# Linear attention stage: the decayed-query products move from the Vector engine to GpSimd, with new ScalarE waits guarding the shared factor buffers

A Trainium2 kernel in raw Bass, reviewed for correctness before it was run.

## The reference

~~~python
import jax
import jax.numpy as jnp
from jax import lax
import numpy as np
D_MODEL = 1024
BATCH = 1
SEQ = 128
DEPTH = 1
DEC_BATCH = 1
DEC_SEQ = 1024
PAST_LEN = 128
GRID_W = 64
MIX_W = D_MODEL
GLA_WIDTH = 512
GLA_HEADS = 4
GLA_DK = 64
GLA_DV = 128
GLA_LORA = 16
GLA_GATE_NORM = 16.0
GLA_CHUNK = 64
SWA_WIDTH = 512
SWA_HEAD_DIM = 64
SWA_HEADS = 8
SWA_KV_HEADS = 2
SWA_GROUP = 4
WINDOW = 128
ATTN_BLOCK = 128
ROPE_BASE = 10000.0
N_EXPERTS = 64
TOP_K = 8
N_EXPERT_GROUPS = 8
TOPK_GROUPS = 4
EXPERT_FF = 128
SHARED_FF = 256
ROUTED_SCALE = 2.5
EPS = 1e-6
IN_SIZES = (256, 256, 512, 512, 32, 512, 128, 128)
IN_COLS = 2336
kernel_name = "hybrid_gla_swa_moe_diffusion_step"
def rms_norm(x, g):
    xf = x.astype(jnp.float32)
    y = xf * lax.rsqrt(jnp.mean(xf * xf, axis=-1, keepdims=True) + EPS)
    return (y * g.astype(jnp.float32)).astype(x.dtype)
def adaln_params(cond, w_ada, b_ada):
    mod = jax.nn.silu(cond) @ w_ada + b_ada
    return [m[:, None, :] for m in jnp.split(mod, 6, axis=-1)]
def modulate(xn, shift, scale):
    return xn * (1 + scale) + shift
def split_cols(h):
    offs = np.cumsum(IN_SIZES)[:-1].tolist()
    return jnp.split(h, offs, axis=-1)
def axial_rope(x):
    t = x.shape[1]
    rows = t // GRID_W
    row = jnp.repeat(jnp.arange(rows), GRID_W)
    col = jnp.tile(jnp.arange(GRID_W), rows)
    half = SWA_HEAD_DIM // 2
    quarter = half // 2
    inv_freq = ROPE_BASE ** (-jnp.arange(quarter, dtype=jnp.float32) / quarter)
    def rot(xa, pos):
        ang = pos.astype(jnp.float32)[:, None] * inv_freq[None, :]
        cos = jnp.cos(ang)[None, :, None, :]
        sin = jnp.sin(ang)[None, :, None, :]
        x1, x2 = xa[..., :quarter], xa[..., quarter:]
        return jnp.concatenate([x1 * cos - x2 * sin, x1 * sin + x2 * cos], axis=-1)
    xf = x.astype(jnp.float32)
    out = jnp.concatenate([rot(xf[..., :half], row), rot(xf[..., half:], col)], axis=-1)
    return out.astype(x.dtype)
def sink_softmax(scores, sink, mask=None):
    if mask is not None:
        scores = jnp.where(mask, scores, -jnp.inf)
    m = jnp.maximum(jnp.max(scores, axis=-1, keepdims=True), sink)
    p = jnp.exp(scores - m)
    return p / (jnp.sum(p, axis=-1, keepdims=True) + jnp.exp(sink - m))
def gla_chunked(q, k, v, log_a, s0):
    b, t, h, dk = q.shape
    dv = v.shape[-1]
    n = t // GLA_CHUNK
    def to_chunks(z):
        return z.astype(jnp.float32).reshape(b, n, GLA_CHUNK, h, z.shape[-1]).transpose(1, 0, 3, 2, 4)
    causal = jnp.tril(jnp.ones((GLA_CHUNK, GLA_CHUNK), dtype=bool))
    def step(s, inp):
        qc, kc, vc, ac = inp
        cum = jnp.cumsum(ac, axis=2)
        o_inter = jnp.einsum('bhtk,bhkv->bhtv', qc * jnp.exp(cum), s)
        diff = cum[:, :, :, None, :] - cum[:, :, None, :, :]
        decay = jnp.exp(jnp.where(causal[None, None, :, :, None], diff, -jnp.inf))
        att = jnp.einsum('bhtk,bhsk,bhtsk->bhts', qc, kc, decay)
        o_intra = jnp.einsum('bhts,bhsv->bhtv', att, vc)
        last = cum[:, :, -1:, :]
        s_new = jnp.exp(last[:, :, 0, :, None]) * s + jnp.einsum(
            'bhsk,bhsv->bhkv', kc * jnp.exp(last - cum), vc)
        return s_new, o_inter + o_intra
    s_fin, o = lax.scan(step, s0.astype(jnp.float32),
                        (to_chunks(q), to_chunks(k), to_chunks(v), to_chunks(log_a)))
    o = o.transpose(1, 0, 3, 2, 4).reshape(b, t, h, dv)
    return o, s_fin
def gla_branch(q, k, v, g, lora, s0_f, s0_b, wa_f, ba_f, wa_b, ba_b, norm_g):
    b, t, _ = q.shape
    q = q.reshape(b, t, GLA_HEADS, GLA_DK) * (GLA_DK ** -0.5)
    k = k.reshape(b, t, GLA_HEADS, GLA_DK)
    v = v.reshape(b, t, GLA_HEADS, GLA_DV)
    lora_f, lora_b = jnp.split(lora, 2, axis=-1)
    def log_gate(z, wa, ba):
        pre = (z @ wa + ba).astype(jnp.float32)
        return (jax.nn.log_sigmoid(pre) / GLA_GATE_NORM).reshape(b, t, GLA_HEADS, GLA_DK)
    la_f = log_gate(lora_f, wa_f, ba_f)
    la_b = log_gate(lora_b, wa_b, ba_b)
    o_f, s_f = gla_chunked(q, k, v, la_f, s0_f)
    flip = lambda z: jnp.flip(z, axis=1)
    o_b, s_b = gla_chunked(flip(q), flip(k), flip(v), flip(la_b), s0_b)
    o = rms_norm(o_f + flip(o_b), norm_g)
    gate = jax.nn.silu(g.reshape(b, t, GLA_HEADS, GLA_DV).astype(jnp.float32))
    out = (o * gate).reshape(b, t, GLA_WIDTH).astype(g.dtype)
    return out, s_f.astype(v.dtype), s_b.astype(v.dtype)
def context_attention(q, k, v, sink):
    b, t = q.shape[:2]
    nb = t // ATTN_BLOCK
    qb = q.reshape(b, nb, ATTN_BLOCK, SWA_KV_HEADS, SWA_GROUP, SWA_HEAD_DIM).transpose(1, 0, 2, 3, 4, 5)
    sink_b = sink.astype(jnp.float32).reshape(SWA_KV_HEADS, SWA_GROUP)[None, :, :, None, None]
    scale = SWA_HEAD_DIM ** -0.5
    def one_block(qi):
        s = jnp.einsum('bqkgd,bskd->bkgqs', qi, k, preferred_element_type=jnp.float32) * scale
        p = sink_softmax(s, sink_b)
        return jnp.einsum('bkgqs,bskd->bqkgd', p.astype(v.dtype), v)
    o = lax.map(one_block, qb)
    return o.transpose(1, 0, 2, 3, 4, 5).reshape(b, t, SWA_WIDTH)
def latent_attention(q, k, v, k_ctx, v_ctx, sink):
    b, t = q.shape[:2]
    nb = t // ATTN_BLOCK
    lc = k_ctx.shape[1]
    qb = q.reshape(b, nb, ATTN_BLOCK, SWA_KV_HEADS, SWA_GROUP, SWA_HEAD_DIM)
    pad = ((0, 0), (ATTN_BLOCK, ATTN_BLOCK), (0, 0), (0, 0))
    kb = jnp.pad(k, pad).reshape(b, nb + 2, ATTN_BLOCK, SWA_KV_HEADS, SWA_HEAD_DIM)
    vb = jnp.pad(v, pad).reshape(b, nb + 2, ATTN_BLOCK, SWA_KV_HEADS, SWA_HEAD_DIM)
    kwin = jnp.concatenate([kb[:, :-2], kb[:, 1:-1], kb[:, 2:]], axis=2)
    vwin = jnp.concatenate([vb[:, :-2], vb[:, 1:-1], vb[:, 2:]], axis=2)
    blk = jnp.arange(nb)
    t_abs = blk[:, None] * ATTN_BLOCK + jnp.arange(ATTN_BLOCK)[None, :]
    s_abs = blk[:, None] * ATTN_BLOCK - ATTN_BLOCK + jnp.arange(3 * ATTN_BLOCK)[None, :]
    band = ((jnp.abs(t_abs[:, :, None] - s_abs[:, None, :]) <= WINDOW)
            & (s_abs[:, None, :] >= 0) & (s_abs[:, None, :] < t))
    mask = jnp.concatenate([jnp.ones((nb, ATTN_BLOCK, lc), dtype=bool), band], axis=-1)
    mask = mask[None, :, None, None, :, :]
    scale = SWA_HEAD_DIM ** -0.5
    s_ctx = jnp.einsum('bnqkgd,bskd->bnkgqs', qb, k_ctx, preferred_element_type=jnp.float32)
    s_band = jnp.einsum('bnqkgd,bnskd->bnkgqs', qb, kwin, preferred_element_type=jnp.float32)
    scores = jnp.concatenate([s_ctx, s_band], axis=-1) * scale
    sink_b = sink.astype(jnp.float32).reshape(SWA_KV_HEADS, SWA_GROUP)[None, None, :, :, None, None]
    p = sink_softmax(scores, sink_b, mask).astype(v.dtype)
    o = (jnp.einsum('bnkgqs,bskd->bnqkgd', p[..., :lc], v_ctx)
         + jnp.einsum('bnkgqs,bnskd->bnqkgd', p[..., lc:], vwin))
    return o.reshape(b, t, SWA_WIDTH)
def moe(x, router_w, router_bias, wg, wu, wd, swg, swu, swd):
    b, t, d = x.shape
    xt = x.reshape(b * t, d)
    scores = jax.nn.sigmoid((xt @ router_w).astype(jnp.float32))
    sel = scores + router_bias.astype(jnp.float32)
    grouped = sel.reshape(b * t, N_EXPERT_GROUPS, N_EXPERTS // N_EXPERT_GROUPS)
    group_score = jnp.sum(lax.top_k(grouped, 2)[0], axis=-1)
    _, top_groups = lax.top_k(group_score, TOPK_GROUPS)
    gmask = jnp.any(top_groups[..., None] == jnp.arange(N_EXPERT_GROUPS), axis=-2)
    emask = jnp.repeat(gmask, N_EXPERTS // N_EXPERT_GROUPS, axis=-1)
    _, idx = lax.top_k(jnp.where(emask, sel, -jnp.inf), TOP_K)
    w = jnp.take_along_axis(scores, idx, axis=-1)
    w = w / jnp.sum(w, axis=-1, keepdims=True) * ROUTED_SCALE
    gates = jnp.sum((idx[..., None] == jnp.arange(N_EXPERTS)).astype(jnp.float32) * w[..., None], axis=-2)
    h = jax.nn.silu(jnp.einsum('td,edf->tef', xt, wg)) * jnp.einsum('td,edf->tef', xt, wu)
    routed = jnp.einsum('tef,efd->td', h * gates[..., None].astype(h.dtype), wd)
    shared = (jax.nn.silu(xt @ swg) * (xt @ swu)) @ swd
    return (routed + shared).reshape(b, t, d)
def setup_inputs(seed: int = 0) -> dict:
    key = jax.random.key(seed)
    ks = jax.random.split(key, 32)
    L, D = DEPTH, D_MODEL
    def nrm(k, shape, scale):
        return jax.random.normal(k, shape, jnp.float32) * scale
    return {
        "x_prompt": nrm(ks[0], (BATCH, SEQ, D), 1.0),
        "x_sample": nrm(ks[1], (DEC_BATCH, DEC_SEQ, D), 1.0),
        "c": nrm(ks[2], (DEC_BATCH, D), 1.0),
        "cache_swa_k": nrm(ks[3], (DEC_BATCH, L, PAST_LEN, SWA_KV_HEADS, SWA_HEAD_DIM), 1.0),
        "cache_swa_v": nrm(ks[4], (DEC_BATCH, L, PAST_LEN, SWA_KV_HEADS, SWA_HEAD_DIM), 1.0),
        "state_gla_fwd": nrm(ks[5], (DEC_BATCH, L, GLA_HEADS, GLA_DK, GLA_DV), 0.5),
        "state_gla_bwd": nrm(ks[6], (DEC_BATCH, L, GLA_HEADS, GLA_DK, GLA_DV), 0.5),
        "c_ctx": nrm(ks[7], (D,), 1.0),
        "w_ada": nrm(ks[8], (L, D, 6 * D), 0.5 * D ** -0.5),
        "b_ada": nrm(ks[9], (L, 6 * D), 0.02),
        "norm_attn_g": 1.0 + nrm(ks[10], (L, D), 0.05),
        "norm_ffn_g": 1.0 + nrm(ks[11], (L, D), 0.05),
        "w_in": nrm(ks[12], (L, D, IN_COLS), D ** -0.5),
        "gla_wa_f": nrm(ks[13], (L, GLA_LORA, GLA_HEADS * GLA_DK), GLA_LORA ** -0.5),
        "gla_ba_f": nrm(ks[14], (L, GLA_HEADS * GLA_DK), 0.1),
        "gla_wa_b": nrm(ks[15], (L, GLA_LORA, GLA_HEADS * GLA_DK), GLA_LORA ** -0.5),
        "gla_ba_b": nrm(ks[16], (L, GLA_HEADS * GLA_DK), 0.1),
        "gla_norm_g": 1.0 + nrm(ks[17], (L, GLA_DV), 0.05),
        "swa_sink": nrm(ks[18], (L, SWA_HEADS), 0.5),
        "w_out": nrm(ks[19], (L, MIX_W, D), MIX_W ** -0.5),
        "router_w": nrm(ks[20], (L, D, N_EXPERTS), D ** -0.5),
        "router_bias": nrm(ks[21], (L, N_EXPERTS), 0.01),
        "exp_w_gate": nrm(ks[22], (L, N_EXPERTS, D, EXPERT_FF), D ** -0.5),
        "exp_w_up": nrm(ks[23], (L, N_EXPERTS, D, EXPERT_FF), D ** -0.5),
        "exp_w_down": nrm(ks[24], (L, N_EXPERTS, EXPERT_FF, D), EXPERT_FF ** -0.5),
        "sh_w_gate": nrm(ks[25], (L, D, SHARED_FF), D ** -0.5),
        "sh_w_up": nrm(ks[26], (L, D, SHARED_FF), D ** -0.5),
        "sh_w_down": nrm(ks[27], (L, SHARED_FF, D), SHARED_FF ** -0.5),
        "final_norm_g": 1.0 + nrm(ks[28], (D,), 0.05),
    }
def reference(x_prompt, x_sample, c, cache_swa_k, cache_swa_v, state_gla_fwd, state_gla_bwd,
              c_ctx, w_ada, b_ada, norm_attn_g, norm_ffn_g, w_in, gla_wa_f, gla_ba_f,
              gla_wa_b, gla_ba_b, gla_norm_g, swa_sink, w_out, router_w, router_bias,
              exp_w_gate, exp_w_up, exp_w_down, sh_w_gate, sh_w_up, sh_w_down, final_norm_g):
    xc = x_prompt
    xl = x_sample
    new_k, new_v, new_sf, new_sb = [], [], [], []
    for l in range(DEPTH):
        gla_p = (gla_wa_f[l], gla_ba_f[l], gla_wa_b[l], gla_ba_b[l], gla_norm_g[l])
        moe_p = (router_w[l], router_bias[l], exp_w_gate[l], exp_w_up[l], exp_w_down[l],
                 sh_w_gate[l], sh_w_up[l], sh_w_down[l])
        b, t, _ = xc.shape
        sh1, sc1, g1, sh2, sc2, g2 = adaln_params(c_ctx[None, :], w_ada[l], b_ada[l])
        h = modulate(rms_norm(xc, norm_attn_g[l]), sh1, sc1)
        q_g, k_g, v_g, g_g, lora, q_s, k_s, v_s = split_cols(h @ w_in[l])
        s_zero = jnp.zeros((b, GLA_HEADS, GLA_DK, GLA_DV), jnp.float32)
        gla_out, s_f, s_b = gla_branch(q_g, k_g, v_g, g_g, lora, s_zero, s_zero, *gla_p)
        kc = k_s.reshape(b, t, SWA_KV_HEADS, SWA_HEAD_DIM)
        vc = v_s.reshape(b, t, SWA_KV_HEADS, SWA_HEAD_DIM)
        attn_out = context_attention(q_s.reshape(b, t, SWA_HEADS, SWA_HEAD_DIM), kc, vc, swa_sink[l])
        xc = xc + g1 * (jnp.concatenate([gla_out, attn_out], axis=-1) @ w_out[l])
        xc = xc + g2 * moe(modulate(rms_norm(xc, norm_ffn_g[l]), sh2, sc2), *moe_p)
        new_k.append(kc)
        new_v.append(vc)
        new_sf.append(s_f)
        new_sb.append(s_b)
        b, t, _ = xl.shape
        sh1, sc1, g1, sh2, sc2, g2 = adaln_params(c, w_ada[l], b_ada[l])
        h = modulate(rms_norm(xl, norm_attn_g[l]), sh1, sc1)
        q_g, k_g, v_g, g_g, lora, q_s, k_s, v_s = split_cols(h @ w_in[l])
        gla_out, _, _ = gla_branch(q_g, k_g, v_g, g_g, lora,
                                   state_gla_fwd[:, l], state_gla_bwd[:, l], *gla_p)
        ql = axial_rope(q_s.reshape(b, t, SWA_HEADS, SWA_HEAD_DIM))
        kl = axial_rope(k_s.reshape(b, t, SWA_KV_HEADS, SWA_HEAD_DIM))
        vl = v_s.reshape(b, t, SWA_KV_HEADS, SWA_HEAD_DIM)
        attn_out = latent_attention(ql, kl, vl, cache_swa_k[:, l], cache_swa_v[:, l], swa_sink[l])
        xl = xl + g1 * (jnp.concatenate([gla_out, attn_out], axis=-1) @ w_out[l])
        xl = xl + g2 * moe(modulate(rms_norm(xl, norm_ffn_g[l]), sh2, sc2), *moe_p)
    y_prompt = rms_norm(xc, final_norm_g)
    y_sample = rms_norm(xl, final_norm_g)
    new_cache_swa_k = jnp.stack(new_k, axis=1)
    new_cache_swa_v = jnp.stack(new_v, axis=1)
    new_state_gla_fwd = jnp.stack(new_sf, axis=1)
    new_state_gla_bwd = jnp.stack(new_sb, axis=1)
    return (y_prompt, y_sample, new_cache_swa_k, new_cache_swa_v, new_state_gla_fwd, new_state_gla_bwd)
_drawn_inputs = setup_inputs
def setup_inputs(seed=0):
    import zlib
    import numpy as np
    out = dict(_drawn_inputs(seed))
    spreads = {}
    factors = {'state_gla_fwd': 8.0, 'state_gla_bwd': 8.0, 'gla_norm_g': 2.678, 'swa_sink': 8.0}
    for name, (base, spread) in spreads.items():
        noise = np.random.default_rng([zlib.crc32(name.encode()), seed]).standard_normal(out[name].shape)
        drawn = base * np.exp(spread * noise) if base else spread * noise
        out[name] = jnp.asarray(drawn.astype(out[name].dtype))
    for name, factor in factors.items():
        out[name] = (out[name] * factor).astype(out[name].dtype)
    return out
~~~

## The kernel before

This version passed the check below.

Parts that the change does not touch are left out, as marked.

~~~python
from contextlib import ExitStack
import concourse.bass as bass
from concourse import mybir
F32 = mybir.dt.float32
BF16 = mybir.dt.bfloat16
I32 = mybir.dt.int32
ALU = mybir.AluOpType
ACT = mybir.ActivationFunctionType
AX = mybir.AxisListType
P = 128
D = 1024
KD = D // P
NT = 9
T = NT * P
EPS = 1e-6
HEADS = 4
DK, DV = 64, 128
FF = 128
FS = 256
NE = 64
TOPK = 8
C_QK, C_VG, C_GG, C_LORA, C_QS, C_KV = (0, 512), (512, 512), (1024, 512), (1536, 32), (1568, 512), (2080, 256)
V_CTX, V_C, V_NA, V_NF, V_BADA, V_BAF, V_BAB, V_ROWS = 0, 8, 16, 24, 32, 80, 82, 84
def cond_of(t):
    return 0 if t == 0 else 1
def project(nc, dram, keep):
    with ExitStack() as ctx:
        def sb(name, shape, dt=F32):
            return ctx.enter_context(nc.sbuf_tensor(name, shape, dt))
        def sem(name):
            return nc.alloc_semaphore(name)
        RING = 3
# ... lines 33 to 37 left out
        NX = 3
# ... lines 39 to 45 left out
        psA = ctx.enter_context(nc.psum_tensor("psA", [P, 512], F32))
        psT = ctx.enter_context(nc.psum_tensor("psT", [P, 2, D], F32))
        NB = 3
        psP = ctx.enter_context(nc.psum_tensor("psP", [P, NB, 512], F32))
# ... lines 50 to 81 left out
        def dest(kind, m, t):
            if kind == "qk":
                return keep["qkT"][:, m, t * 384:(t + 1) * 384]
            if kind == "lora":
                return keep["loraT"][:, t * 384:(t + 1) * 384]
# ... lines 87 to 124 left out
        def _(pe):
# ... lines 126 to 152 left out
            TURNED_BEFORE = {0: range(5), 1: (5, 6), 2: (7, 8)}
# ... lines 154 to 279 left out
def linear_attention(nc, dram, keep):
    with ExitStack() as ctx:
        def sb(name, shape, dt=F32):
            return ctx.enter_context(nc.sbuf_tensor(name, shape, dt))
        def ps(name, shape):
            return ctx.enter_context(nc.psum_tensor(name, shape, F32))
        def sem(name):
            return nc.alloc_semaphore(name)
        G = 3
        W = G * P
        NG = NT // G
        UNITS = [(g, m) for g in range(NG) for m in range(4)]
        NU = len(UNITS)
        CAP = 80.0 * 16.0
# ... lines 294 to 303 left out
        cum = sb("cum", [P, 2, W])
        fac = [sb(f"fac{i}", [P, 7, W]) for i in range(2)]
        (F64, F32L, F16, FQD, FKD, FQI, FKS) = range(7)
        pr = [sb(f"pr{i}", [P, 4, W]) for i in range(2)]
        kz = [sb(f"kz{i}", [P, 3, W]) for i in range(4)]
        ksT = [sb(f"ksT{i}", [P, W]) for i in range(2)]
        ks = [sb(f"ks{i}", [P, G, P]) for i in range(2)]
        qi12 = sb("qi", [P, 2, T])
        qi = [qi12[:, 0, :], qi12[:, 1, :], keep["qkT"][:, 0, :], keep["qkT"][:, 1, :]]
        elast = sb("elast", [P, 4, NT])
        AT = [sb(f"AT{m}", [P, G, 2, P]) for m in range(4)]
        S = sb("S", [P, 4, NT, P])
# ... lines 316 to 328 left out
        pre_done, pre_read, soft_done, la_done, cum_done, dif_done = (
            sem("pre_done"), sem("pre_read"), sem("soft_done"), sem("la_done"), sem("cum_done"), sem("dif_done"))
        nba_done, key_done, qi_done = sem("nba_done"), sem("key_done"), sem("qi_done")
        act_step, dve_step = sem("gla_act_step"), sem("gla_dve_step")
        fac_done, prod_done = sem("fac_done"), sem("prod_done")
        score_done, kst_done, at_done, ks_done = sem("score_done"), sem("kst_done"), sem("at_done"), sem("ks_done")
        delta_done, s_done, pv_done, intra_done = sem("delta_done"), sem("s_done"), sem("pv_done"), sem("intra_done")
# ... lines 336 to 339 left out
            v = ap.rearrange("p (n h b) -> p n h b", h=2, b=b)
            return v[:, :, 0, :], v[:, :, 1, :]
        def sides(ap, b, m):
            lo, hi = halves(ap, b)
            return (hi, lo) if m < 2 else (lo, hi)
        block = ctx.enter_context(nc.Block())
        @block.sync
        def _(sp):
            sp.wait_ge(zeroed, 1)
            for strip in range(4):
                sp.dma_start(wab[32 * strip:32 * strip + 16, 0:256], dram["gla_wa_f"]).then_inc(const_in, 16)
                sp.dma_start(wab[32 * strip + 16:32 * strip + 32, 256:512], dram["gla_wa_b"]).then_inc(const_in, 16)
            sp.dma_start(mask[:], dram["gla_mask"]).then_inc(const_in, 16)
            sp.dma_start(normg[:], dram["gla_norm_g"].to_broadcast([P, P])).then_inc(const_in, 16)
            sp.dma_start(S0[:, 0:2, :], dram["state_f"].rearrange("(m p) v -> p m v", p=P)).then_inc(const_in, 16)
            sp.dma_start(S0[:, 2:4, :], dram["state_b"].rearrange("(m p) v -> p m v", p=P)).then_inc(const_in, 16)
            sp.wait_ge(s_done, 4)
            sp.dma_start(dram["new_f"].rearrange("(m p) v -> p m v", p=P), S[:, 0:2, 0, :]).then_inc(state_out, 16)
            sp.dma_start(dram["new_b"].rearrange("(m p) v -> p m v", p=P), S[:, 2:4, 0, :]).then_inc(state_out, 16)
            sp.wait_ge(state_out, 32)
        @block.tensor
        def _(pe):
            def pre(u):
                g, m = UNITS[u]
                if u >= 1:
                    pe.wait_ge(pre_read, u)
                else:
                    pe.wait_ge(const_in, 192)
                pe.matmul(ps_pre[:, 0:W], wab[:, m * P:(m + 1) * P], keep["loraT"][:, g * W:(g + 1) * W],
                          start=True, stop=True).then_inc(pre_done, 1)
            def scores(u):
                g, m = UNITS[u]
                b = u % 2
                pe.wait_ge(prod_done, u + 1)
                if u >= 2:
                    pe.wait_ge(at_done, u - 1)
                z = kz[m]
                heads = (slice(0, DK), slice(DK, 2 * DK))
                for i in range(G):
                    tile = slice(i * P, (i + 1) * P)
                    outs = [sides(ps_a[b][:, h, tile], 16, m) for h in range(2)]
                    for h, rows in enumerate(heads):
                        pe.matmul(outs[h][1], z[rows, 0, tile], sides(pr[b][rows, 3, tile], 16, m)[1], start=True, stop=True)
                    for h, rows in enumerate(heads):
                        pe.matmul(outs[h][0], z[rows, 1, tile], sides(pr[b][rows, 3, tile], 16, m)[0], start=True, stop=False)
                    for h, rows in enumerate(heads):
                        pe.matmul(outs[h][0], z[rows, 2, tile], sides(pr[b][rows, 2, tile], 16, m)[0], start=False, stop=True)
                for lv, size in ((1, 32), (0, 64)):
                    for i in range(G):
                        tile = slice(i * P, (i + 1) * P)
                        for n in range(P // (2 * size)):
                            lo = slice(2 * size * n, 2 * size * n + size)
                            hi = slice(2 * size * n + size, 2 * size * (n + 1))
                            q, k = (hi, lo) if m < 2 else (lo, hi)
                            for h, rows in enumerate(heads):
                                w = pr[b][rows, lv, tile]
                                last = pe.matmul(ps_a[b][:, h, tile][k, q], w[:, k], w[:, q], start=True, stop=True)
                last.then_inc(score_done, 1)
            def turn_keys(u):
                b = u % 2
                pe.wait_ge(key_done, u + 1)
                if u >= 1:
                    pe.wait_ge(ks_done, u)
                for i in range(G):
                    last = pe.transpose(ps_t[:, i * P:(i + 1) * P], ksT[b][:, i * P:(i + 1) * P], keep["ident"][:])
                last.then_inc(kst_done, 1)
            def delta(u):
                g, m = UNITS[u]
                pe.wait_ge(ks_done, u + 1)
                if u >= 1:
                    pe.wait_ge(s_done, u)
                for i in range(G):
                    for h in range(2):
                        head = 2 * (m % 2) + h
                        last = pe.matmul(ps_d[DK * h:DK * h + DK, i * P:(i + 1) * P], ks[u % 2][:, i, DK * h:DK * h + DK],
                                         keep["vg"][:, g * G + i, head * DV:(head + 1) * DV], start=True, stop=True)
                last.then_inc(delta_done, 1)
            def intra(g):
                pe.wait_ge(at_done, 4 * g + 4)
                for i in range(G):
                    t = g * G + i
                    if t >= 1:
                        pe.wait_ge(intra_done, t)
                    for head in range(HEADS):
                        for d in range(2):
                            last = pe.matmul(ps_o[:, head * DV:(head + 1) * DV], AT[2 * d + head // 2][:, i, head % 2, :],
                                             keep["vg"][:, t, head * DV:(head + 1) * DV], start=(d == 0), stop=(d == 1))
                    last.then_inc(pv_done, 1)
            pre(0)
            pre(1)
            pre(2)
            for u in range(NU + 1):
                if u < NU:
                    scores(u)
                    turn_keys(u)
                if u + 3 < NU:
                    pre(u + 3)
                if u >= 1:
                    delta(u - 1)
                    if UNITS[u - 1][1] == 3:
                        intra(UNITS[u - 1][0])
            for n, t in enumerate(range(1, NT)):
                pe.wait_ge(rec_done, 29)
                pe.wait_ge(qi_done, NU)
                if n >= 2:
                    pe.wait_ge(osum_done, n - 1)
                for half in range(2):
                    for d in range(2):
                        m = 2 * d + half
                        edge = t == (1, NT - 1)[d]
                        for h in range(2):
                            rows = slice(DK * h, DK * h + DK)
                            st = S0[rows, m, :] if edge else S[rows, m, t + (-1, 1)[d], :]
                            last = pe.matmul(ps_i[n % 2][:, h, half, :], qi[m][rows, t * P:(t + 1) * P], st,
                                             start=(d == 0), stop=(d == 1))
                last.then_inc(inter_done, 1)
        @block.scalar
        def _(act):
            nc.scalar.preload_act_table_set("natural_log_exp_and_others")
            steps = [0]
            def step(ins):
                steps[0] += 1
                ins.then_inc(act_step, 1)
                act.wait_ge(act_step, steps[0])
            def soft(u):
                g, m = UNITS[u]
                b = u % 2
                act.wait_ge(pre_done, u + 1)
                if u >= 2:
                    act.wait_ge(la_done, u - 1)
                if u == 0:
                    act.wait_ge(nba_done, 1)
                step(act.activation(lg[b][:], ps_pre[:, 0:W], ACT.Abs, bias=keep["vcol"][:, V_BAF + m:V_BAF + m + 1]))
                act.activation(ng[b][:], ps_pre[:, 0:W], ACT.Relu, scale=-1.0, bias=nba[:, m:m + 1]).then_inc(pre_read, 1)
                step(act.activation(lg[b][:], lg[b][:], ACT.Exp, scale=-1.0))
                act.activation(lg[b][:], lg[b][:], ACT.Ln, bias=1.0).then_inc(soft_done, 1)
            def factors(u):
                g, m = UNITS[u]
                b = u % 2
                act.wait_ge(dif_done, u + 1)
                c = 1.0 / 16.0
                step(act.activation(fac[b][:, FQD, :], fac[b][:, FKD, :], ACT.Exp, scale=c))
                act.activation(fac[b][:, FKD, :], fac[b][:, FKD, :], ACT.Exp, scale=-c)
                for f, size in ((F32L, 32), (F16, 16)):
                    fq, fk = sides(fac[b][:, f, :], size, m)
                    act.activation(fq, fq, ACT.Exp, scale=c)
                    act.activation(fk, fk, ACT.Exp, scale=-c)
                cq, ck = sides(cum[:, b, :], 64, m)
                fq, fk = sides(fac[b][:, F64, :], 64, m)
                for i in range(G):
                    act.activation(fq[:, i, :], cq[:, i, :], ACT.Exp, scale=c, bias=off[:, b, 0, i:i + 1])
                    act.activation(fk[:, i, :], ck[:, i, :], ACT.Exp, scale=-c, bias=off[:, b, 1, i:i + 1])
                whole, part, sign = (FQI, FKS, -c) if m < 2 else (FKS, FQI, c)
                act.activation(fac[b][:, whole, :], cum[:, b, :], ACT.Exp, scale=-sign)
                for i in range(G):
                    tile = slice(i * P, (i + 1) * P)
                    act.activation(fac[b][:, part, tile], cum[:, b, tile], ACT.Exp, scale=sign, bias=off[:, b, 2, i:i + 1])
                act.activation(elast[:, m, g * G:(g + 1) * G], off[:, b, 2, :], ACT.Exp).then_inc(fac_done, 1)
            def move_keys(u):
                act.wait_ge(kst_done, u + 1)
                if u >= 2:
                    act.wait_ge(delta_done, u - 1)
                act.activation(ks[u % 2][:].rearrange("p i k -> p (i k)"), ps_t[:, 0:W], ACT.Copy).then_inc(ks_done, 1)
            soft(0)
            soft(1)
            factors(0)
            soft(2)
            factors(1)
            for u in range(NU + 1):
                if u >= 1:
                    move_keys(u - 1)
                    if u + 2 < NU:
                        soft(u + 2)
                if u + 2 < NU:
                    factors(u + 2)
            act.wait_ge(pv_done, NT)
            for t in range(NT):
                src = keep["vg"][:, t, :] if t == 0 else osum[t % 2]
                act.wait_ge(intra_done if t == 0 else osum_done, 1 if t == 0 else t)
                for head in range(HEADS):
                    step(act.activation(sq[:, head * DV:(head + 1) * DV], src[:, head * DV:(head + 1) * DV], ACT.Square,
                                        accum_out=ms[:, t, head:head + 1]))
                step(act.activation(lnm[:, t, :], ms[:, t, :], ACT.Ln, scale=1.0 / DV, bias=keep["eps"][:]))
                act.activation(rs[:, t, :], lnm[:, t, :], ACT.Exp, scale=-0.5).then_inc(rs_done, 1)
        @block.gpsimd
        def _(pool):
            pool.memset(wab[:], 0.0).then_inc(zeroed, 1)
            for i in range(4):
                pool.memset(kz[i][:], 0.0).then_inc(zeroed, 1)
            pool.wait_ge(zeroed, 5)
            for u, (g, m) in enumerate(UNITS):
                b = u % 2
                q = keep["qkT"][:, m % 2, g * W:(g + 1) * W]
                k = keep["qkT"][:, 2 + m % 2, g * W:(g + 1) * W]
                z = kz[m]
                pool.wait_ge(fac_done, u + 1)
                if u >= 2:
                    pool.wait_ge(score_done, u - 1)
                for lv, f, size in ((0, F64, 64), (1, F32L, 32)):
                    for src, wq in ((q, 0), (k, 1)):
                        pool.tensor_tensor(sides(pr[b][:, lv, :], size, m)[wq], sides(src, size, m)[wq],
                                           sides(fac[b][:, f, :], size, m)[wq], ALU.mult)
                pool.tensor_tensor(sides(pr[b][:, 2, :], 16, m)[0], sides(q, 16, m)[0], sides(fac[b][:, F16, :], 16, m)[0], ALU.mult)
                pool.tensor_tensor(pr[b][:, 3, :], q, fac[b][:, FQD, :], ALU.mult)
                pool.tensor_tensor(sides(z[:, 0, :], 16, m)[1], sides(k, 16, m)[1], sides(fac[b][:, FKD, :], 16, m)[1], ALU.mult)
                pool.tensor_tensor(sides(z[:, 1, :], 16, m)[0], sides(k, 16, m)[0], sides(fac[b][:, FKD, :], 16, m)[0], ALU.mult)
                pool.tensor_tensor(sides(z[:, 2, :], 16, m)[1], sides(k, 16, m)[1], sides(fac[b][:, F16, :], 16, m)[1], ALU.mult).then_inc(prod_done, 1)
            for t in range(NT):
                g3 = keep["gg"][:, t, :].rearrange("p (h v) -> p h v", h=HEADS)
                pool.tensor_tensor(g3, g3, normg[:].unsqueeze(1).to_broadcast([P, HEADS, DV]), ALU.mult).then_inc(gate_done, 1)
        @block.vector
        def _(dve):
            steps = [0]
            def step(ins):
                steps[0] += 1
                ins.then_inc(dve_step, 1)
                dve.wait_ge(dve_step, steps[0])
            dve.memset(restart[:], 1.0).then_inc(dve_step, 1)
            steps[0] = 1
            dve.wait_ge(dve_step, 1)
            step(dve.memset(restart[:].rearrange("p (n b) -> p n b", b=P)[:, :, 0:1], 0.0))
            for m in range(3):
                dve.memset(AT[m][:], 0.0)
            step(dve.memset(AT[3][:], 0.0))
            def cumulate(u):
                g, m = UNITS[u]
                b = u % 2
                dve.wait_ge(soft_done, u + 1)
                dve.scalar_tensor_tensor(out=la[:], in0=ng[b][:], scalar=-1.0, in1=lg[b][:],
                                         op0=ALU.mult, op1=ALU.subtract).then_inc(la_done, 1)
                dve.wait_ge(la_done, u + 1)
                if u >= 2:
                    dve.wait_ge(prod_done, u - 1)
                c = cum[:, b, :]
                c3 = c.rearrange("p (n b) -> p n b", b=P)
                if m < 2:
                    dve.tensor_tensor_scan(c, restart[:], la[:], 0.0, ALU.mult, ALU.add).then_inc(cum_done, 1)
                    end = c3[:, :, P - 1]
                else:
                    step(dve.tensor_tensor_scan(tmp[:], restart[:], la[:], 0.0, ALU.mult, ALU.add))
                    dve.tensor_tensor(c, la[:], tmp[:], ALU.subtract).then_inc(cum_done, 1)
                    end = tmp[:].rearrange("p (n b) -> p n b", b=P)[:, :, P - 1]
                dve.wait_ge(cum_done, u + 1)
                for f, size in ((FKD, 8), (F32L, 32), (F16, 16)):
                    n = 2 * size
                    cv = c.rearrange("p (n b) -> p n b", b=n)
                    at = size - 1 if m < 2 else size
                    last = dve.tensor_tensor(fac[b][:, f, :].rearrange("p (n b) -> p n b", b=n), cv,
                                             cv[:, :, at:at + 1].to_broadcast([P, W // n, n]), ALU.subtract)
                middle = c3[:, :, 63 if m < 2 else 64]
                dve.tensor_scalar(off[:, b, 0, :], middle, -1.0 / 16.0, None, ALU.mult)
                dve.tensor_scalar(off[:, b, 1, :], middle, 1.0 / 16.0, None, ALU.mult)
                step(dve.tensor_scalar(off[:, b, 2, :], end, 1.0 / 16.0, None, ALU.mult))
                dve.tensor_scalar(fac[b][:, FKD, :], fac[b][:, FKD, :], CAP, -CAP, ALU.min, ALU.max).then_inc(dif_done, 1)
            def decayed_keys(u):
                g, m = UNITS[u]
                b = u % 2
                dve.wait_ge(fac_done, u + 1)
                if u >= 2:
                    dve.wait_ge(kst_done, u - 1)
                dve.tensor_tensor(ksT[b][:], keep["qkT"][:, 2 + m % 2, g * W:(g + 1) * W], fac[b][:, FKS, :],
                                  ALU.mult).then_inc(key_done, 1)
            def decayed_queries(u):
                g, m = UNITS[u]
                dve.wait_ge(prod_done, u + 1)
                q = keep["qkT"][:, m % 2, g * W:(g + 1) * W]
                dve.tensor_tensor(qi[m][:, g * W:(g + 1) * W], q, fac[u % 2][:, FQI, :], ALU.mult).then_inc(qi_done, 1)
            def keep_scores(u):
                g, m = UNITS[u]
                dve.wait_ge(score_done, u + 1)
                if u >= 4:
                    dve.wait_ge(pv_done, G * g)
                sel = mask[:, m // 2, :].unsqueeze(1).to_broadcast([P, 2, P])
                for i in range(G):
                    last = dve.copy_predicated(AT[m][:, i, :, :], sel, ps_a[u % 2][:, :, i * P:(i + 1) * P])
                last.then_inc(at_done, 1)
            def keep_delta(u):
                g, m = UNITS[u]
                dve.wait_ge(delta_done, u + 1)
                dve.tensor_copy(S[:, m, g * G:(g + 1) * G, :],
                                ps_d[:, 0:W].rearrange("p (i v) -> p i v", i=G)).then_inc(s_done, 1)
            def keep_intra(g):
                for i in range(G):
                    t = g * G + i
                    dve.wait_ge(pv_done, t + 1)
                    dve.tensor_copy(keep["vg"][:, t, :], ps_o[:]).then_inc(intra_done, 1)
            dve.tensor_scalar(nba[:], keep["vcol"][:, V_BAF:V_BAF + 4], -1.0, None, ALU.mult).then_inc(nba_done, 1)
            dve.wait_ge(const_in, 192)
            cumulate(0)
            cumulate(1)
            decayed_keys(0)
            for u in range(NU + 1):
                if u < NU:
                    decayed_queries(u)
                if u + 2 < NU:
                    cumulate(u + 2)
                if u + 1 < NU:
                    decayed_keys(u + 1)
                if u >= 1:
                    keep_delta(u - 1)
                    if UNITS[u - 1][1] == 3:
                        keep_intra(UNITS[u - 1][0])
                if u < NU:
                    keep_scores(u)
            dve.wait_ge(s_done, NU)
            done = 0
            for n in range(7):
                for m in range(4):
                    t = 1 + n if m < 2 else NT - 1 - n
                    before = S0[:, m, :] if n == 0 else S[:, m, t + (-1 if m < 2 else 1), :]
                    if n:
                        dve.wait_ge(rec_done, done - 3)
                    dve.scalar_tensor_tensor(out=S[:, m, t, :], in0=before, scalar=elast[:, m, t:t + 1], in1=S[:, m, t, :],
                                             op0=ALU.mult, op1=ALU.add).then_inc(rec_done, 1)
                    done += 1
            dve.wait_ge(rec_done, done)
            dve.memset(tmp[:, 0:1], 0.0).then_inc(rec_done, 1)
            def finish(t):
                src = keep["vg"][:, t, :] if t == 0 else osum[t % 2]
                s3 = src.rearrange("p (h v) -> p h v", h=HEADS)
                dve.wait_ge(rs_done, t + 1)
                step(dve.tensor_tensor(s3, s3, rs[:, t, :].unsqueeze(2).to_broadcast([P, HEADS, DV]), ALU.mult))
                dve.wait_ge(gate_done, t + 1)
                dve.tensor_tensor(keep["gg"][:, t, :], src, keep["gg"][:, t, :], ALU.mult).then_inc(gla_done, 1)
            for t in range(1, NT + 1):
                if t < NT:
                    dve.wait_ge(inter_done, t)
                    if t >= 3:
                        dve.wait_ge(gla_done, t - 1)
                    for h in range(2):
                        def mine(ap):
                            return ap.rearrange("p (m h v) -> p h m v", h=2, v=DV)[:, h, :, :]
                        last = dve.tensor_tensor(mine(osum[t % 2]), ps_i[(t - 1) % 2][:, h, :, :],
                                                 mine(keep["vg"][:, t, :]), ALU.add)
                    last.then_inc(osum_done, 1)
                finish(t - 1)
def window_attention(nc, dram, keep):
    with ExitStack() as ctx:
        def sb(name, shape, dt=F32):
            return ctx.enter_context(nc.sbuf_tensor(name, shape, dt))
        def ps(name, shape):
            return ctx.enter_context(nc.psum_tensor(name, shape, F32))
        def sem(name):
            return nc.alloc_semaphore(name)
        NH, HD = 8, 64
        ITEMS, RING, FIRST = 8, 3, 16
        SLOTS = 10
        SCALE = HD ** -0.5
        ck = sb("cache_k", [P, P])
        cv = sb("cache_v", [P, P])
        rope = sb("rope", [P, 8, 2, HD])
        bias = sb("band", [P, 896])
        sink = sb("sink", [P, NH])
        rq = [sb(f"rq{i}", [P, 640]) for i in range(2)]
        rt = sb("rt", [P, 640])
        kT = sb("kT", [P, SLOTS * P])
        NQ = 2
        qT = [sb(f"qT{i}", [P, 4, P]) for i in range(NQ)]
        NP_ = 4
        sc = [sb(f"sc{i}", [P, 512]) for i in range(NP_)]
        prT = [sb(f"prT{i}", [P, 512]) for i in range(4)]
        mx = sb("att_mx", [P, NT, NH])
        nmx = sb("att_nmx", [P, NT, NH])
        sm = sb("att_sm", [P, NT, NH])
        es = sb("att_es", [P, NT, NH])
        rden = sb("att_rden", [P, NT, NH])
        ring = [sb(f"ada_ring{i}", [P, KD, 512]) for i in range(RING)]
        row = sb("ada_row", [P, 512])
        zero = sb("zero_row", [P, D])
        zeroed, sums_zero = sem("zero_made"), sem("sums_zero")
        ps_q = ps("ps_q", [P, 512])
        ps_k = ps("ps_k", [P, 512])
        ps_s = [ps(f"ps_s{i}", [P, 512]) for i in range(2)]
        ps_p = [ps(f"ps_p{i}", [P, 512]) for i in range(2)]
        ps_o = [ps(f"ps_ao{i}", [P, 512]) for i in range(2)]
        condZ = sb("condZ2", [P, KD, 32])
        const_in, cond_zero, cond_kept = sem("att_const_in"), sem("cond2_zeroed"), sem("cond2_kept")
        ring_in = [sem(f"ada_ring_in{i}") for i in range(RING)]
        ada_done, row_kept, row_turned, mod_kept = sem("ada2_done"), sem("ada2_row_kept"), sem("ada2_row_turned"), sem("mod_kept")
        rope_step, rope_done = sem("rope_step"), sem("rope_done")
        kT_done, kT_kept, qT_done, qT_kept = sem("kT_done"), sem("kT_kept"), sem("qT_done"), sem("qT_kept")
        s_done, m_done, p_done, pT_done, pT_act, pT_dve = sem("qk_done"), sem("max_done"), sem("p_done"), sem("pT_done"), sem("pT_act"), sem("pT_dve")
        o_done, es_in, es_done, den_done, att_done, step_done = (sem("o_done"), sem("es_in"), sem("es_done"),
                                                                 sem("den_done"), sem("att_done"), sem("att_step"))
        STEPS = [(t, g * 4 + r) for t in range(NT) for r in range(4) for g in range(2)]
        def windows(t):
            if t == 0:
                return [(0, 9, 1)]
            lo, hi = max(1, t - 1), min(8, t + 1)
            return [(0, 0, 1), (P, lo, hi - lo + 1)]
        def width(t):
            return P * sum(n for _, _, n in windows(t))
        def values(slot, g):
            cols = slice(P + g * HD, P + g * HD + HD)
            if slot == 0:
                return cv[:, g * HD:(g + 1) * HD]
            return keep["kv"][:, slot % 9, cols]
        block = ctx.enter_context(nc.Block())
        @block.sync
        def _(sp):
            sp.dma_start(ck[:], dram["cache_k"]).then_inc(const_in, 16)
            sp.dma_start(cv[:], dram["cache_v"]).then_inc(const_in, 16)
            sp.dma_start(rope[:], dram["rope"]).then_inc(const_in, 16)
            sp.dma_start(bias[:], dram["band"]).then_inc(const_in, 16)
            sp.dma_start(sink[:], dram["sink"].to_broadcast([P, NH])).then_inc(const_in, 16)
            for i in range(ITEMS):
                if i >= RING:
                    sp.wait_ge(ada_done, i - RING + 1)
                c0 = FIRST * P + i * 512
                sp.dma_start(ring[i % RING][:], dram["w_ada"].rearrange("(j p) n -> p j n", p=P)[:, :, c0:c0 + 512]).then_inc(ring_in[i % RING], 16)
                if i == 0:
                    sp.wait_ge(zeroed, 1)
                for k in range(*((2 * i, 2 * i + 2) if i < 2 else (i + 2, i + 3))):
                    rows = dram["y"][k % 2].rearrange("(p t) n -> p t n", p=P)[:, 4 * (k // 2):4 * (k // 2) + 4, :]
                    sp.dma_start(rows, zero[:].unsqueeze(1).to_broadcast([P, 4, D])).then_inc(sums_zero, 16)
            sp.wait_ge(sums_zero, 160)
        @block.gpsimd
        def _(pool):
            pool.memset(zero[:], 0.0).then_inc(zeroed, 1)
            pool.wait_ge(const_in, 80)
            for n, t in enumerate(range(1, NT)):
                if n >= 2:
                    pool.wait_ge(qT_done, n)
                    pool.wait_ge(kT_done, n + 1)
                r = rq[n % 2]
                for src, dst, heads in ((keep["qs"][:, t, :], slice(0, 512), 8), (keep["kv"][:, t, 0:128], slice(512, 640), 2)):
                    cos = rope[:, t - 1, 0, :].unsqueeze(1).to_broadcast([P, heads, HD])
                    o3 = r[:, dst].rearrange("p (h d) -> p h d", d=HD)
                    pool.tensor_tensor(o3, src.rearrange("p (h d) -> p h d", d=HD), cos, ALU.mult)
                    x4 = src.rearrange("p (h a b d) -> p h a b d", a=2, b=2, d=16)
                    t4 = rt[:, dst].rearrange("p (h a b d) -> p h a b d", a=2, b=2, d=16)
                    s4 = rope[:, t - 1, 1, :].rearrange("p (a b d) -> p a b d", a=2, b=2)
                    for b in range(2):
                        last = pool.tensor_tensor(t4[:, :, :, b, :], x4[:, :, :, 1 - b, :],
# ... lines 774 to 779 left out
        def _(pe):
# ... lines 781 to 852 left out
            N = len(STEPS) // 2
# ... lines 854 to 876 left out
        def _(act):
# ... lines 878 to 899 left out
            N = len(STEPS) // 2
# ... lines 901 to 922 left out
        def _(dve):
# ... lines 924 to 959 left out
            N = len(STEPS) // 2
# ... lines 961 to 978 left out
HALF = P // 2
NBMAX = 104
TAB = NBMAX + 4
SUM_ROWS = T + P
NOWHERE = 1 << 20
def out_and_route(nc, dram, keep):
    with ExitStack() as ctx:
        def sb(name, shape, dt=F32):
            return ctx.enter_context(nc.sbuf_tensor(name, shape, dt))
        def ps(name, shape):
            return ctx.enter_context(nc.psum_tensor(name, shape, F32))
        def sem(name):
            return nc.alloc_semaphore(name)
        GE = 8
# ... lines 993 to 1022 left out
        M = sb("r_M", [P, NT, NE])
# ... lines 1024 to 1071 left out
        QUARTERS = [(w, c, q) for w in range(4) for c in range(2) for q in range(2)]
# ... lines 1073 to 1494 left out
def experts(nc, dram, keep):
    with ExitStack() as ctx:
        def sb(name, shape, dt=F32):
            return ctx.enter_context(nc.sbuf_tensor(name, shape, dt))
        def ps(name, shape):
            return ctx.enter_context(nc.psum_tensor(name, shape, F32))
        def sem(name):
            return nc.alloc_semaphore(name)
        NW = 8
        AHEAD = 4
        FOURS = NBMAX // 4
# ... lines 1506 to 1740 left out
def combine(nc, dram, keep):
    with ExitStack() as ctx:
        def sb(name, shape, dt=F32):
            return ctx.enter_context(nc.sbuf_tensor(name, shape, dt))
        def sem(name):
            return nc.alloc_semaphore(name)
        H = D // 2
        NS = 4
        NB = 6
# ... lines 1750 to 1757 left out
        ps_r = [ctx.enter_context(nc.psum_tensor(f"ps_r7_{i}", [P, 512], F32)) for i in range(2)]
# ... lines 1759 to 1833 left out
def program(nc, dram):
    with ExitStack() as ctx:
        def sb(name, shape, dt=F32):
            return ctx.enter_context(nc.sbuf_tensor(name, shape, dt))
# ... lines 1838 to 1845 left out
        dram["h2"] = nc.dram_tensor("h2_rows", (T, D), F32, kind="Internal").ap()
        dram["y"] = [nc.dram_tensor(f"sum_rows{i}", (2 * SUM_ROWS, D), F32, kind="Internal").ap() for i in range(2)]
# ... lines 1848 to 1850 left out
        with ExitStack() as mixer:
            def sb(name, shape, dt=F32):
                return mixer.enter_context(nc.sbuf_tensor(name, shape, dt))
# ... lines 1854 to 1856 left out
            with ExitStack() as inner:
                def sb(name, shape, dt=F32):
                    return inner.enter_context(nc.sbuf_tensor(name, shape, dt))
                keep["vg"] = sb("vg", [P, NT, 512])
                keep["kv"] = sb("kv", [P, NT, 256])
                keep["qkT"] = sb("qkT", [P, 4, T])
                keep["loraT"] = sb("loraT", [P, T])
                stage(project)
                stage(linear_attention)
                stage(window_attention)
            with ExitStack() as late:
                def sb(name, shape, dt=F32):
                    return late.enter_context(nc.sbuf_tensor(name, shape, dt))
# ... lines 1870 to 1874 left out
                with nc.sbuf_tensor("h2T", [P, KD, T], F32) as h2T:
# ... lines 1876 to 1904 left out
def kernel(**inputs):
# ... lines 1906 to 1932 left out
    dram = {n: nc.dram_tensor("in_" + n, x.shape, mybir.dt.from_np(x.dtype), kind="ExternalInput").ap() for n, x in host.items()}
    dram["x"] = lambda t: dram["xp"] if t == 0 else dram["xs"][(t - 1) * P:t * P, :]
    for n, s in outs:
        dram[n] = nc.dram_tensor("out_" + n, s, F32, kind="ExternalOutput").ap()
# ... lines 1937 to 1942 left out
~~~

## The change

The product of the queries with the inter-tile decay factor (`FQI`) is taken off the Vector engine, whose queue in this stage is long, and appended to GpSimd's per-unit list of products. GpSimd already holds `q` and `fac[b]` for the unit, so the new multiply needs no further wait and signals `qi_done` as before. ScalarE now waits on `qi_done` and `key_done` before it refills a `fac` buffer, because the end of a Vector `cumulate` no longer implies that the `FQI` factors have been read.

~~~diff
--- before.py
+++ after.py
@@ -476,8 +476,11 @@
             def factors(u):
                 g, m = UNITS[u]
                 b = u % 2
                 act.wait_ge(dif_done, u + 1)
+                if u >= 2:
+                    act.wait_ge(qi_done, u - 1)
+                    act.wait_ge(key_done, u - 1)
                 c = 1.0 / 16.0
                 step(act.activation(fac[b][:, FQD, :], fac[b][:, FKD, :], ACT.Exp, scale=c))
                 act.activation(fac[b][:, FKD, :], fac[b][:, FKD, :], ACT.Exp, scale=-c)
                 for f, size in ((F32L, 32), (F16, 16)):
@@ -543,8 +546,9 @@
                 pool.tensor_tensor(pr[b][:, 3, :], q, fac[b][:, FQD, :], ALU.mult)
                 pool.tensor_tensor(sides(z[:, 0, :], 16, m)[1], sides(k, 16, m)[1], sides(fac[b][:, FKD, :], 16, m)[1], ALU.mult)
                 pool.tensor_tensor(sides(z[:, 1, :], 16, m)[0], sides(k, 16, m)[0], sides(fac[b][:, FKD, :], 16, m)[0], ALU.mult)
                 pool.tensor_tensor(sides(z[:, 2, :], 16, m)[1], sides(k, 16, m)[1], sides(fac[b][:, F16, :], 16, m)[1], ALU.mult).then_inc(prod_done, 1)
+                pool.tensor_tensor(qi[m][:, g * W:(g + 1) * W], q, fac[b][:, FQI, :], ALU.mult).then_inc(qi_done, 1)
             for t in range(NT):
                 g3 = keep["gg"][:, t, :].rearrange("p (h v) -> p h v", h=HEADS)
                 pool.tensor_tensor(g3, g3, normg[:].unsqueeze(1).to_broadcast([P, HEADS, DV]), ALU.mult).then_inc(gate_done, 1)
         @block.vector
@@ -598,13 +602,8 @@
                 if u >= 2:
                     dve.wait_ge(kst_done, u - 1)
                 dve.tensor_tensor(ksT[b][:], keep["qkT"][:, 2 + m % 2, g * W:(g + 1) * W], fac[b][:, FKS, :],
                                   ALU.mult).then_inc(key_done, 1)
-            def decayed_queries(u):
-                g, m = UNITS[u]
-                dve.wait_ge(prod_done, u + 1)
-                q = keep["qkT"][:, m % 2, g * W:(g + 1) * W]
-                dve.tensor_tensor(qi[m][:, g * W:(g + 1) * W], q, fac[u % 2][:, FQI, :], ALU.mult).then_inc(qi_done, 1)
             def keep_scores(u):
                 g, m = UNITS[u]
                 dve.wait_ge(score_done, u + 1)
                 if u >= 4:
@@ -628,10 +627,8 @@
             cumulate(0)
             cumulate(1)
             decayed_keys(0)
             for u in range(NU + 1):
-                if u < NU:
-                    decayed_queries(u)
                 if u + 2 < NU:
                     cumulate(u + 2)
                 if u + 1 < NU:
                     decayed_keys(u + 1)
~~~

## The check

The check is the build for the chip, then a run in the instruction-level simulator with its race detector on. The run must end, and the outputs must be finite and agree with the reference within bounds. The ways it can end:

A. it passes
B. a data race: two accesses to the same memory (SBUF, PSUM or DRAM) that nothing orders, a PSUM bank conflict among them
C. a semaphore race: a wait that different increments can meet, or an increment or clear that is not ordered with a wait and can change what the wait sees
D. deadlock or hang: instructions wait on each other for ever, whether the build finds the cycle, the simulator stops, or the run times out
E. NaN or inf turns up in an output or on the way
F. wrong values: finite, but they differ from the reference by more than the check allows
G. a read of memory that was never written or still holds another tile's data, or an access out of bounds
H. the build refuses the kernel: no space, an operand or instruction that the hardware rules do not allow, or a check of the builder such as low-precision accumulation
I. the chip stops the program with an error

## The review, before the run

**`fac[b][:, FQI, :]`.** ScalarE writes it in `factors(u)` and GpSimd now reads it last in unit u. The next writer is `factors(u+2)`. It waits `act.wait_ge(qi_done, u - 1)`, which for that call is `qi_done >= u+1`, so units 0..u are finished. This wait is necessary: `prod_done` fires one instruction before the `qi` product, so the old chain through `cumulate` no longer covers it. Safe.

**`fac[b][:, FKS, :]`.** `decayed_keys(u)` precedes `cumulate(u+2)` on the Vector engine, so `dif_done` already covered this buffer. The `key_done` wait is redundant and harmless.

**`FKD`, `F32L`, `F16` and `cum`.** The Vector engine rewrites them in `cumulate(u+2)` after `prod_done >= u+1`. All their GpSimd readers come at or before the instruction that carries `prod_done`. Safe.

**Counts.** `UNITS` has 3 × 4 = 12 entries and GpSimd increments `qi_done` 12 times. TensorE waits `qi_done, NU` = 12. ScalarE's largest wait is 10, at u = 11. One engine makes all increments in order, so no wait can be met by the wrong one.

**Deadlock.** `factors(2)` waits for `qi_done` 1 and `key_done` 1. Both follow from `fac_done` 1, which `factors(0)` gave earlier. In general `factors(u)` needs GpSimd unit u−2, which needs `fac_done` u−1 and `score_done` u−3, both from earlier work. `dif_done` u+1 already required `prod_done` u−1, and the new increment sits on the next GpSimd instruction with no wait between. No cycle.

**The Vector engine's lost wait.** `decayed_queries` also held that engine at `prod_done >= u+1`. `cumulate` carries its own wait on `prod_done`, `keep_scores` waits on `score_done`, and the final `osum` writes follow `inter_done`, which follows `qi_done` 12. Nothing else visible leaned on the removed wait.

**Legality, shapes and numerics.** All three operands are [128, 384] fp32 in SBUF, so GpSimd may run the product. It is the same fp32 multiply, and no PSUM is involved. No reference to `decayed_queries` remains.

**The alias in `qi`: least trust.** The list is `qi = [qi12[:, 0, :], qi12[:, 1, :], keep["qkT"][:, 0, :], keep["qkT"][:, 1, :]]`. For m = 2 and m = 3 the new product therefore overwrites `q` in place.

- m = 0 against m = 2: unit 4g's `qi` read and unit 4g+2's write hit the same columns. Unit 4g+2 waits `fac_done`, which follows ScalarE's wait for unit 4g's `qi_done`. Ordered.
- Inside unit 4g+2: six earlier GpSimd products read that column range. The last is `pool.tensor_tensor(pr[b][:, 3, :], q, fac[b][:, FQD, :], ALU.mult)`. Three `z` products later `qi` overwrites the range. GpSimd waits on nothing between these. The preceding product increments `prod_done`, but GpSimd never waits for it. Unit 4g+3 repeats this on the other column.

The old code made the writer wait `dve.wait_ge(prod_done, u + 1)`. Now only program order on one engine stands between the reads and the write. The values should be right: the Trainium skill's "GPSIMD Engine Reference" has each core process its own 16 partitions in queue order, and these are elementwise operations. The race detector is another matter if it asks for a semaphore between conflicting accesses of one engine.

The surrounding code behaves as if it does. ScalarE uses `step(...)` between reading `FKD` for `FQD` and overwriting `FKD`, purely write after read. The Vector engine waits on its own `gla_done` before refilling `osum`. GpSimd waits on its own `zeroed` before writing `kz`. No non-TensorE counterexample is visible. A `pool.wait_ge(prod_done, u + 1)` before the `qi` product would close the gap.

Chances: A 0.41, B 0.52, C 0.01, D 0.02, E 0.005, F 0.02, G 0.005, H 0.01, I 0.00.

Forecast: B

## The result

The version failed with a data race.

~~~text
RaceCondition: Single-core race (core 0)
WRITE(qkT) without proper synchronization with prior op READ(qkT) which is Pool instruction #31, but this WRITE is only synchronized with Pool instructions through #20.
Prior Instruction I-2419 :  PL TensorTensor wait:S[score_done]>=1 out=[dt.float32@pr0_set:[[1536, 128], [128, 3], [1, 64]]] in=[dt.float32@qkT_set:[[4608, 128], [128, 3], [1, 64]], dt.float32@fac0_set:[[2688, 128], [128, 3], [1, 64]]] op=AluOpType.mult 
Current Instruction I-2428 :  PL TensorTensor out=[dt.float32@qkT_set:[[4608, 128], [1, 384]]] in=[dt.float32@qkT_set:[[4608, 128], [1, 384]], dt.float32@fac0_set+1920:[[2688, 128], [1, 384]]] op=AluOpType.mult  update:S[qi_done]++1
~~~

## The repair

A later version passed the same check. Against the failing version:

~~~diff
--- before.py
+++ after.py
@@ -541,18 +541,20 @@
                 for lv, f, size in ((0, F64, 64), (1, F32L, 32)):
                     for src, wq in ((q, 0), (k, 1)):
                         pool.tensor_tensor(sides(pr[b][:, lv, :], size, m)[wq], sides(src, size, m)[wq],
                                            sides(fac[b][:, f, :], size, m)[wq], ALU.mult)
                 pool.tensor_tensor(sides(pr[b][:, 2, :], 16, m)[0], sides(q, 16, m)[0], sides(fac[b][:, F16, :], 16, m)[0], ALU.mult)
                 pool.tensor_tensor(pr[b][:, 3, :], q, fac[b][:, FQD, :], ALU.mult)
                 pool.tensor_tensor(sides(z[:, 0, :], 16, m)[1], sides(k, 16, m)[1], sides(fac[b][:, FKD, :], 16, m)[1], ALU.mult)
                 pool.tensor_tensor(sides(z[:, 1, :], 16, m)[0], sides(k, 16, m)[0], sides(fac[b][:, FKD, :], 16, m)[0], ALU.mult)
                 pool.tensor_tensor(sides(z[:, 2, :], 16, m)[1], sides(k, 16, m)[1], sides(fac[b][:, F16, :], 16, m)[1], ALU.mult).then_inc(prod_done, 1)
+                if m >= 2:
+                    pool.wait_ge(prod_done, u + 1)
                 pool.tensor_tensor(qi[m][:, g * W:(g + 1) * W], q, fac[b][:, FQI, :], ALU.mult).then_inc(qi_done, 1)
             for t in range(NT):
                 g3 = keep["gg"][:, t, :].rearrange("p (h v) -> p h v", h=HEADS)
                 pool.tensor_tensor(g3, g3, normg[:].unsqueeze(1).to_broadcast([P, HEADS, DV]), ALU.mult).then_inc(gate_done, 1)
         @block.vector
         def _(dve):
             steps = [0]
             def step(ins):
                 steps[0] += 1
~~~

## Why

**The fault.** The change appends `pool.tensor_tensor(qi[m][:, g * W:(g + 1) * W], q, fac[b][:, FQI, :], ALU.mult).then_inc(qi_done, 1)` to each GpSimd unit. For m = 0 and 1, `qi[m]` is separate memory, `qi12`. For m = 2 and 3 it is `keep["qkT"][:, 0, :]` and `keep["qkT"][:, 1, :]`, the same columns that the unit reads as `q`. There the product overwrites in place what earlier products of its own unit read, with no semaphore wait between reads and write.

The deleted `decayed_queries` did the same in-place write on the Vector engine, after `dve.wait_ge(prod_done, u + 1)`. That wait ordered the write behind all of the unit's GpSimd reads. The move dropped it.

**How the message comes about.** The prior instruction carries `wait:S[score_done]>=1`. GpSimd waits `score_done, u - 1`, so u = 2, that is g = 0, m = 2, b = 0. Its output is `pr0` with runs of 64, and its `qkT` and `fac0` operands show no offset. That is the unit's first product, the `F64` one on `q`.

A unit holds nine products and then the `qi` product. The current instruction, I-2428, is nine after I-2419: it is unit 2's `qi` product. Its output and its first input are the same 384 `qkT` columns, and `fac0_set+1920` is 5 × 384, the `FQI` slot.

"Only synchronized with Pool instructions through #20" fits too. If within the units only the products are numbered, ten a unit, then counting back from #31, unit 2's first product, unit 1 starts at #21, so #20 is unit 0's `qi` product. That is what the new `qi_done` wait in `factors(2)` guarantees through `fac_done`. This numbering is inferred, since the tool does not show how it counts. No wait on GpSimd before unit 2's write covers any product of unit 2.

By the code, unit 3 has the same gap on the other column, and so have m = 2 and 3 of the later groups. The run reported only one.

**The repair.** Only the added `if m >= 2:` and `pool.wait_ge(prod_done, u + 1)` differ. `prod_done` sits on the ninth product, after every product that reads `q`, and one increment is made per unit. The value u+1 therefore means this unit's nine are done before the overwrite starts. The guard leaves m = 0 and 1 alone, where the output is not `q`. It cannot deadlock: the awaited increment comes from the instruction just before it in the same queue.

The repair supplies the ordering that the detector asked for, rather than hiding the access.

**What has nothing to do with the fault.** The ScalarE waits on `qi_done` and `key_done` stay in the passing version. The first protects `FQI` from being refilled too early. The second looks redundant, because `decayed_keys(u)` precedes `cumulate(u+2)` on the Vector engine. The kernel before passed with neither, but there the Vector engine made the `qi` products; no run of the moved product without either wait is shown.

**Not settled.** No run shows whether the values of the failing version would have been right. The check stopped at the race.

## On a chip

Probably only the checker objects. The Trainium skill's "GPSIMD Engine Reference" lets each core start the next instruction when its own share of the last is finished, and warns about partitions that a different core wrote. Here the reads and the overwrite of any partition fall to one core, with at least three products between them, but no page promises this write-after-read order outright and nothing was run on a chip.

## The review in hindsight

The review was right. The deciding step was to expand the list `qi = [...]`, see that m = 2 and 3 write `q` in place, and set this against the deleted `dve.wait_ge(prod_done, u + 1)`. It then judged the detector's strictness from the surrounding code: `step(...)` between ScalarE's read and overwrite of `FKD` is the same write-after-read case on one engine. The wait it proposed is the repair, apart from the `m >= 2` guard.

One detail is wrong. It says "six earlier GpSimd products read that column range". Six products run up to the last such read, but two of them take `k`, from `keep["qkT"][:, 2 + m % 2, ...]`. Only four read `q`: the two in the `lv` loop, `pr[b][:, 2, :]` and `pr[b][:, 3, :]`. The conclusion does not depend on this.

## What to carry to other kernels

When an instruction moves from one engine to another, list what its old wait ordered, including reads that the new engine itself makes. Expand every alias first: a product that is separate memory on some trips can be in place on others. In the run above the race detector did not accept program order on GpSimd for a write after reads of the same bytes. A wait on the engine's own completion semaphore passed.
